# A change to a kernel

A Trainium2 kernel in raw Bass. Each change is traced through the code before it is run; then its result is given, and at the end why.

## The inputs

From the reference program:

~~~python
D_MODEL = 1024
BATCH = 1
SEQ = 256
DEPTH = 1
N_META = 16
RMS_EPS = 1e-6
N_HEADS = 16
HEAD_DIM = 64
ATTN_WIDTH = N_HEADS * HEAD_DIM
ROT_DIM = HEAD_DIM // 4
ROPE_THETA = 500000.0
IDX_HEADS = 8
IDX_DIM = 64
IDX_ROT_DIM = IDX_DIM // 4
TOPK_KEYS_MAX = 256
Q_BLOCK = 128
SSM_INNER = 2 * D_MODEL
SSM_HEAD_DIM = 64
SSM_HEADS = SSM_INNER // SSM_HEAD_DIM
SSM_GROUPS = 4
SSM_STATE = 128
CONV_WIDTH = 4
CONV_CH = SSM_INNER + 2 * SSM_GROUPS * SSM_STATE
CHUNK = 128
N_EXPERTS = 32
TOP_K = 4
EXPERT_FF = D_MODEL
SWIGLU_LIMIT = 7.0
SWIGLU_ALPHA = 1.702
N_BRANCH = 2
IN_SPLITS = (ATTN_WIDTH, ATTN_WIDTH, ATTN_WIDTH, IDX_HEADS * IDX_DIM, IDX_DIM, IDX_HEADS, SSM_INNER, SSM_INNER, SSM_GROUPS * SSM_STATE, SSM_GROUPS * SSM_STATE, SSM_HEADS, N_BRANCH * D_MODEL)
IN_WIDTH = sum(IN_SPLITS)
kernel_name = "hybrid_dsa_ssd_moe_block"
_drawn_inputs = setup_inputs
def setup_inputs(seed: int = 0) -> dict:
    key = jax.random.key(seed)
    ks = jax.random.split(key, 21)
    def nrm(k, shape, scale):
        return jax.random.normal(k, shape, jnp.float32) * scale
    dt0 = jnp.exp(jax.random.uniform(ks[6], (DEPTH, SSM_HEADS), jnp.float32) * (math.log(0.1) - math.log(0.001)) + math.log(0.001))
    return {
        'x': nrm(ks[0], (BATCH, SEQ, D_MODEL), 1.0),
        'meta_tokens': nrm(ks[1], (N_META, D_MODEL), 1.0),
        'norm1_g': 1.0 + nrm(ks[2], (DEPTH, D_MODEL), 0.05),
        'w_in': nrm(ks[3], (DEPTH, D_MODEL, IN_WIDTH), D_MODEL ** -0.5),
        'conv_w': nrm(ks[4], (DEPTH, CONV_WIDTH, CONV_CH), CONV_WIDTH ** -0.5),
        'conv_b': nrm(ks[5], (DEPTH, CONV_CH), 0.02),
        'dt_bias': dt0 + jnp.log(-jnp.expm1(-dt0)),
        'a_log': jnp.log(jax.random.uniform(ks[7], (DEPTH, SSM_HEADS), jnp.float32, 1.0, 16.0)),
        'd_skip': 1.0 + nrm(ks[8], (DEPTH, SSM_HEADS), 0.1),
        'ssm_norm_g': 1.0 + nrm(ks[9], (DEPTH, SSM_INNER), 0.05),
        'w_o_attn': nrm(ks[10], (DEPTH, ATTN_WIDTH, D_MODEL), ATTN_WIDTH ** -0.5),
        'w_o_ssm': nrm(ks[11], (DEPTH, SSM_INNER, D_MODEL), SSM_INNER ** -0.5),
        'w_out': nrm(ks[12], (DEPTH, D_MODEL, D_MODEL), D_MODEL ** -0.5),
        'norm2_g': 1.0 + nrm(ks[13], (DEPTH, D_MODEL), 0.05),
        'w_router': nrm(ks[14], (DEPTH, D_MODEL, N_EXPERTS), D_MODEL ** -0.5),
        'b_router': nrm(ks[15], (DEPTH, N_EXPERTS), 0.01),
        'w_gate_up': nrm(ks[16], (DEPTH, N_EXPERTS, D_MODEL, 2 * EXPERT_FF), D_MODEL ** -0.5),
        'b_gate_up': nrm(ks[17], (DEPTH, N_EXPERTS, 2 * EXPERT_FF), 0.02),
        'w_down': nrm(ks[18], (DEPTH, N_EXPERTS, EXPERT_FF, D_MODEL), EXPERT_FF ** -0.5),
        'b_down': nrm(ks[19], (DEPTH, N_EXPERTS, D_MODEL), 0.02),
        'final_g': 1.0 + nrm(ks[20], (D_MODEL,), 0.05),
    }
def setup_inputs(seed=0):
    import zlib
    import numpy as np
    out = dict(_drawn_inputs(seed))
    spreads = {}
    factors = {'b_gate_up': 5.693, 'b_down': 6.619}
    for name, (base, spread) in spreads.items():
        noise = np.random.default_rng([zlib.crc32(name.encode()), seed]).standard_normal(out[name].shape)
        drawn = base * np.exp(spread * noise) if base else spread * noise
        out[name] = jnp.asarray(drawn.astype(out[name].dtype))
    for name, factor in factors.items():
        out[name] = (out[name] * factor).astype(out[name].dtype)
    return out
~~~

## The kernel

This version passes the check below. Parts that the changes do not touch are left out, as marked.

~~~python
import math
import numpy as np
import concourse.bass as bass
from concourse import mybir
F32 = mybir.dt.float32
BF16 = mybir.dt.bfloat16
I32 = mybir.dt.int32
U32 = mybir.dt.uint32
ALU = mybir.AluOpType
ACT = mybir.ActivationFunctionType
AX = mybir.AxisListType
P = 128
D = 1024
# ... lines 14 to 16 left out
RT = SEQ // P
KD = D // P
# ... lines 19 to 24 left out
SSM_INNER = 2 * D
# ... lines 26 to 30 left out
EXPERTS = 32
TOP_K = 4
FF = D
LIMIT = 7.0
ALPHA = 1.702
EPS = 1e-6
# ... lines 37 to 81 left out
def build(nc, x, meta_tokens, norm1_g, w_in, conv_w, conv_b, dt_bias, a_log, d_skip, ssm_norm_g,
# ... lines 83 to 96 left out
    hrow = mem("hrow", RT * D)[:, :].rearrange("p (t d) -> p t d", t=RT)
# ... lines 98 to 101 left out
    stat = mem("stat", 64)
# ... lines 103 to 118 left out
    def split(ap, a):
        return ap.rearrange("p (a b) -> p a b", a=a)
    early = ssmT.rearrange("p k t -> p (k t)")
    xn = split(early[:, 0:3 * D], 3)
    rows1 = early[:, 3 * D:3 * D + P]
    rows2 = early[:, 3 * D + P:3 * D + 2 * P]
# ... lines 125 to 128 left out
    hmeta = carve(D)
# ... lines 130 to 153 left out
    kraw = split(carve(3 * D), 3)
    qiraw = split(carve(RT * 512), RT)
    gatesT = arena[:, 0:16 * SEQ].rearrange("p (k t) -> p k t", k=16)
    vraw = split(carve(3 * D), 3)
    qraw = split(carve(RT * D), RT)
    attnT = arena[:, 4096 + 3 * D:4096 + 5 * D].rearrange("p (k t) -> p k t", k=KD)
# ... lines 160 to 169 left out
    ao = last_slot[:, 0:RT * D].rearrange("p (t d) -> p t d", t=RT)
# ... lines 171 to 178 left out
    hn2 = split(carve(RT * D), RT)
    carve(2048)
    carve(3 * D)
    hn2T = split(carve(KD * SEQ), KD)
    w_r = split(carve(KD * EXPERTS), KD)
    br_bc = carve(EXPERTS)
    bdn = carve(D)
    gf_bc = carve(D)
    logit, dense_w, routed, posm = (split(carve(2 * EXPERTS), 2) for _ in range(4))
    v8, idxf, e4, w4 = (split(carve(16), 2) for _ in range(4))
    idx8 = split(mem("idx8", 16, U32)[:, :], 2)
    pick = split(carve(2 * 4 * EXPERTS), 2)
    dwT = split(carve(2 * P), 2)
    rstat = carve(16)
    count = carve(EXPERTS)
    flags, seq = carve(96), carve(96)
    n_over_f = carve(1)
    n_over = mem("n_over", 1, I32)
    codes_f = carve(OVERFLOW_MAX)
    codes = mem("codes", OVERFLOW_MAX, I32)
    xe_flat = hnT.rearrange("p k t -> p (k t)")[:, 0:512]
    xe = split(xe_flat, KD)
    actT = hnT.rearrange("p k t -> p (k t)")[:, 512:1024]
    y_sb = hnT.rearrange("p k t -> p (k t)")[:, 1024:1536]
    selT = hnT.rearrange("p k t -> p (k t)")[:, 1536:1792]
    late = ssmT.rearrange("p k t -> p (k t)")
    sel = split(late[:, 0:128], 2)
    selw = split(late[:, 128:384], 2)
# ... lines 207 to 212 stand in the diff
    end = arena.shape[1]
    free_gu = [arena[:, 4096:6144], arena[:, end - 4096:end - 2048], arena[:, end - 2048:end],
               arena[:, 2048:4096],
               arena[:, 7168:9216],
               hrow.rearrange("p t d -> p (t d)")]
    held = {}
    for e, parts in HELD.items():
        for kind, i in parts:
            held[e, kind, i] = [free_gu.pop(0)] if kind == "gu" else [arena[:, 6144:7168], late[:, 3072:4096]]
    held_gu = [key for key in held if key[1] == "gu"]
    held_dn = [key for key in held if key[1] == "dn"]
    PS = nc.alloc_psum_tensor("ps", [P, 8, 512], F32)
    def bank(i):
        return PS[:, i, :]
    def wslot(name):
        n = NB[name] % RING
        return split(weights[:, n * SLOT:(n + 1) * SLOT], KD)
    gu_chunk = [split(weights[:, 0:4 * SLOT], KD)[:, k, :] for k in range(KD)]
    dn_chunk = [weights[:, 4 * SLOT + D * k:4 * SLOT + D * (k + 1)] for k in range(4)] \
        + [last_slot[:, D * k:D * (k + 1)] for k in range(4)]
    def sem(name):
        return nc.alloc_semaphore(name)
    const_in, rows_in, x_in, vec_in, late_in = sem("const_in"), sem("rows_in"), sem("x_in"), sem("vec_in"), sem("late_in")
    slot_in = [sem(f"slot_in{i}") for i in range(RING)]
    cols_ps, cols_ok = sem("cols_ps"), sem("cols_ok")
    sq1, rstd1, xn_ok, xnT_ps, hnT_ok = sem("sq1"), sem("rstd1"), sem("xn_ok"), sem("xnT_ps"), sem("hnT_ok")
    small_ps, small_ok = sem("small_ps"), sem("small_ok")
    zeroed = sem("zeroed")
    dt_dve, dt_act, acs_ps = sem("dt_dve"), sem("dt_act"), sem("acs_ps")
    conv_ps, conv_ok, xbc_ok = sem("conv_ps"), sem("conv_ok"), sem("xbc_ok")
    dve_chain, act_chain, pool_chain = sem("dve_chain"), sem("act_chain"), sem("pool_chain")
    xrow_ps, xrow_ok, bcb_ps, brow_ok, cbm_ok = sem("xrow_ps"), sem("xrow_ok"), sem("bcb_ps"), sem("brow_ok"), sem("cbm_ok")
    abc_ps, arg_ok, exp_ok, decay_ok = sem("abc_ps"), sem("arg_ok"), sem("exp_ok"), sem("decay_ok")
    pool_x = sem("pool_x")
    z_ps, tanh_ok, z_used = sem("z_ps"), sem("tanh_ok"), sem("z_used")
    state_ps, state_ok = sem("state_ps"), sem("state_ok")
    yd_ps, yo_ps, y_read = sem("yd_ps"), sem("yo_ps"), sem("y_read")
    y_ok, ysq_ok, yn_ok, yT_ps, ssmT_ok = sem("y_ok"), sem("ysq_ok"), sem("yn_ok"), sem("yT_ps"), sem("ssmT_ok")
    proj_ps, proj_ok = sem("proj_ps"), sem("proj_ok")
    kmeta_ps, kmeta_ok = sem("kmeta_ps"), sem("kmeta_ok")
    rope_ok = sem("rope_ok")
    turn_ps, turn_ok = sem("turn_ps"), sem("turn_ok")
    idx_ps, relu_ok, relu_used = sem("idx_ps"), sem("relu_ok"), sem("relu_used")
    mask_ok = sem("mask_ok")
    gate_ps, gate_ok, sigm_ok = sem("gate_ps"), sem("gate_ok"), sem("sigm_ok")
    s_ps, s_ok, prob_ok, pT_ps, pTk_ok, pTm_ok, pv_ps, ao_ok = (sem(n) for n in (
        "s_ps", "s_ok", "prob_ok", "pT_ps", "pTk_ok", "pTm_ok", "pv_ps", "ao_ok"))
    aoT_ps, attnT_ok = sem("aoT_ps"), sem("attnT_ok")
    os_ps, os_ok, oa_ps, uT_ok, wo_ps, h2_ok = (sem(n) for n in ("os_ps", "os_ok", "oa_ps", "uT_ok", "wo_ps", "h2_ok"))
    sq2, rstd2, hn2_ok, hn2T_ps = sem("sq2"), sem("rstd2"), sem("hn2_ok"), sem("hn2T_ps")
    logit_ps, negv_ok, e4_ok, dense_ok, route_ps, route_ok = (sem(n) for n in (
        "logit_ps", "negv_ok", "e4_ok", "dense_ok", "route_ps", "route_ok"))
    dwT_ok = sem("dwT_ok")
    bias_in, bias_part, gu_free, dn_free = sem("bias_in"), sem("bias_free"), sem("gu_free"), sem("dn_free")
    gu_in = [sem(f"gu_in{k}") for k in range(KD)]
    held_in = {key: sem("held_in_%d_%s%d" % key) for key in held}
    dn_in = [sem(f"dn_in{k}") for k in range(4)]
    h2T_dve, h2T_act, wr_ok, count_ok = sem("h2T_dve"), sem("h2T_act"), sem("wr_ok"), sem("count_ok")
# ... lines 271 to 278 stand in the diff
            return [(w[:, :, C_KI:C_KI + 72], 0, 72), (w[:, :, C_DT:C_DT + 32], 72, 104)]
        if name[:2] == "OS":
            c, kk = int(name[2]) // 2, int(name[2]) % 2
            w = w_o_ssm[0].rearrange("(k p) n -> p k n", p=P)
            return [(w[:, KD * kk:KD * kk + KD, 512 * c:512 * c + 512], 0, 512)]
        if name[:2] in ("OA", "WO"):
            w = (w_o_attn if name[:2] == "OA" else w_out)[0].rearrange("(k p) n -> p k n", p=P)
            c = int(name[2])
            return [(w[:, :, 512 * c:512 * c + 512], 0, 512)]
        base = {"X": C_X, "Z": C_Z, "K": C_K, "V": C_V, "Q": C_Q, "G": C_GATE}[name[0]]
        at = C_QI if name == "QI" else base + 512 * int(name[1])
        return [(w_in[0].rearrange("(k p) n -> p k n", p=P)[:, :, at:at + 512], 0, 512)]
    def loaded(eng, name):
        n = NB[name]
        uses = sum(2 if BLOCKS[m] == "S" else 1 for m in range(n % RING, n + 1, RING))
        eng.wait_ge(slot_in[n % RING], 16 * uses)
    def used_up(name):
        i = int(name[-1]) if name[-1].isdigit() else 0
        return {"S": (small_ps, 1), "X": (conv_ps, 4 * i + 4), "Z": (z_ps, 2 * i + 2), "K": (kmeta_ps, 1), "V": (kmeta_ps, 1),
                "Q": (proj_ps, 14 if name == "QI" else 10 + 2 * i), "G": (gate_ps, 4 * i + 4), "OS": (os_ps, 4 * (i // 2) + 4),
                "OA": (oa_ps, 4 * i + 4), "WO": (wo_ps, i + 3)}[name if name == "S" else name[:-1]]
    def real(t):
        return slice(N_META + P * t, N_META + P * t + P)
    block = nc.Block()
    with block:
        @block.sync
        def _(sp):
            sp.dma_start(hrow, x[0].rearrange("(t p) d -> p t d", p=P)).then_inc(x_in, 16)
            sp.dma_start(hmeta[0:N_META, :], meta_tokens).then_inc(x_in, 16)
            def load_held(keys):
                for e, kind, i in keys:
                    for part, rows in zip(held[e, kind, i], (2 * i, 2 * i + 1) if kind == "dn" else (i,)):
                        w = w_down if kind == "dn" else w_gate_up
                        sp.dma_start(part, w[0, e, P * rows:P * rows + P, :]).then_inc(held_in[e, kind, i], 16)
            def load_down(e, i):
                src = w_down[0, bass.ds(e, 1), 2 * i * P:(2 * i + 2) * P, :].rearrange("e (k p) n -> p (e k) n", p=P)
                region = weights[:, 4 * SLOT + 2 * D * i:4 * SLOT + 2 * D * (i + 1)] if i < 2 \
                    else last_slot[:, 2 * D * (i - 2):2 * D * (i - 1)]
                sp.dma_start(split(region, 2), src).then_inc(dn_in[i], 16)
# ... lines 318 to 324 stand in the diff
                    sp.dma_start(w_r, w_router[0].rearrange("(k p) n -> p k n", p=P)).then_inc(late_in, 16)
                    sp.dma_start(br_bc, b_router[0].partition_broadcast(P)).then_inc(late_in, 16)
                    sp.dma_start(bdn[0:EXPERTS, :], b_down[0]).then_inc(late_in, 16)
                    sp.dma_start(gf_bc, final_g.partition_broadcast(P)).then_inc(late_in, 16)
                    load_held(held_gu[0:3])
                    load_down(0, 3)
                if n >= RING:
                    sp.wait_ge(*used_up(BLOCKS[n - RING]))
                if name == "X4":
                    sp.wait_ge(hnT_ok, KD)
                    sp.dma_start(bias_raw, b_gate_up[0]).then_inc(bias_in, 16)
                for src, a, b in block_source(name):
                    sp.dma_start(wslot(name)[:, :, a:b], src).then_inc(slot_in[n % RING], 16)
            def load_expert(u, e, peeled=False):
                def place_free(freed, parts, key):
                    ago = 1
                    while peeled and key in HELD.get(u - ago, []):
                        ago += 1
                    sp.wait_ge(freed, (u - ago) * parts + 1 + key[1])
                for k in range(KD):
                    if peeled and ("gu", k) in HELD.get(u, []):
                        continue
                    place_free(gu_free, KD, ("gu", k))
                    load_gate_up(e, k)
                for i in range(4):
                    if not (peeled and ("dn", i) in HELD.get(u, [])):
                        place_free(dn_free, 4, ("dn", i))
                        load_down(e, i)
# ... lines 353 to 367 left out
            sp.wait_ge(scat_ps, 1)
# ... lines 369 to 375 left out
            with sp.If(over > 0):
                sp.wait_ge(codes_ok, 1)
# ... lines 378 to 381 left out
            for t in range(RT):
                sp.wait_ge(out_ok, t + 1)
                sp.dma_start(out[0, P * t:P * t + P, :], final[:, t, :]).then_inc(out_in, 16)
            sp.wait_ge(out_in, 16 * RT)
# ... lines 386 to 418 left out
        def _(pe):
# ... lines 420 to 672 left out
                    pe.wait_ge(uT_ok, m - 1)
                o_proj([(f"OA{m // 4}", k, k) for k in range(KD)], attnT, m, 4 + m % 2, oa_ps)
            pe.wait_ge(uT_ok, 8)
            def out_proj(t, c):
                loaded(pe, f"WO{c}")
                for k in range(KD):
                    mm = pe.matmul(bank(2 * t + c), gatesT[:, k, P * t:P * t + P], wslot(f"WO{c}")[:, k, :],
                                   start=(k == 0), stop=(k == KD - 1))
                mm.then_inc(wo_ps, 1)
            def turn_rows(t):
                pe.wait_ge(h2_ok, 2 * t + 2)
                for k in range(KD):
                    mm = turn(bank(4 + 2 * t + k // 4)[:, P * (k % 4):P * (k % 4) + P], hrow[:, t, P * k:P * k + P])
                mm.then_inc(hn2T_ps, 1)
            def router(t):
                pe.wait_ge(h2T_dve, t + 1)
                pe.wait_ge(h2T_act, t + 1)
                for k in range(KD):
                    mm = pe.matmul(bank(4 + 2 * t)[:, 0:EXPERTS], hn2T[:, k, P * t:P * t + P], w_r[:, k, :],
                                   start=(k == 0), stop=(k == KD - 1))
                mm.then_inc(logit_ps, 1)
            out_proj(0, 0)
            out_proj(0, 1)
            out_proj(1, 0)
            turn_rows(0)
            out_proj(1, 1)
            pe.wait_ge(wr_ok, 1)
# ... lines 700 to 709 stand in the diff
            pe.matmul(bank(6)[:, 32:64], tri_lt, routed[:, 1, :], start=False, stop=True).then_inc(route_ps, 1)
            for t in range(RT):
                mm = pe.matmul(bank(4)[:, 0:32], ones, routed[:, t, :], start=(t == 0), stop=(t == 1))
# ... lines 713 to 718 stand in the diff
                    for c in range(2):
                        pe.matmul(bank(2 * t + c), dwT[0:EXPERTS, t, :], bdn[0:EXPERTS, 512 * c:512 * c + 512],
                                  start=False, stop=False, skip_group_check=True)
            quarters = [(b, a) for b in range(2) for a in range(2)]
            def gather(u):
                pe.wait_ge(hn2_ok, 2)
                pe.wait_ge(sel_ok, u + 1)
                for t in range(RT):
                    for c in range(2):
                        mm = pe.matmul(bank(6)[64 * c:64 * c + 64, :], sel[:, t, :], hn2[:, t, 512 * c:512 * c + 512],
                                       start=(t == 0), stop=(t == RT - 1))
                mm.then_inc(xrow_ps2, 1)
            def turn_tokens(u):
                pe.wait_ge(xrow_sb, u + 1)
                for j in range(4):
                    mm = turn(bank(5)[:, P * j:P * j + P], xrow[:, P * j:P * j + P])
                mm.then_inc(xe_ps, 1)
            def start_bias(u):
                pe.wait_ge(xe_ok, u + 1)
                pe.wait_ge(hot_ok, u + 1)
                for b, a in quarters:
                    mm = pe.matmul(bank(4 + b)[64 * a:64 * a + 64, :], one_expert[0:96, :],
                                   bias_parts[0:96, FF * b + 512 * a:FF * b + 512 * a + 512], start=True, stop=False)
                mm.then_inc(bias_ps, 1)
            def part_of(u, kind, i, peeled):
                if isinstance(u, int) and (u, kind, i) in held:
                    parts = held[u, kind, i]
# ... lines 746 to 756 left out
                        mm = pe.matmul(bank(4 + b)[64 * a:64 * a + 64, :], xe[:, 2 * (k % 4) + k // 4, :],
                                       w[:, FF * b + 512 * a:FF * b + 512 * a + 512], start=False, stop=(k == KD - 1))
                    mm.then_inc(gu_free, 1)
            def turn_selection(u):
                pe.wait_ge(selw_ok, u + 1)
                for t in range(RT):
                    mm = turn(bank(7)[:, P * t:P * t + P], selw[:, t, :])
                mm.then_inc(selT_ps, 1)
            def turn_act(u):
                pe.wait_ge(act_ok, u + 1)
                for j in range(4):
                    mm = turn(bank(4)[:, P * j:P * j + P], act[:, P * j:P * j + P])
                mm.then_inc(actT_ps, 1)
            def down(u, peeled):
                pe.wait_ge(actT_ok, u + 1)
                pe.wait_ge(selT_ok, u + 1)
                for kk in range(KD):
                    a, j = kk // 4, kk % 4
                    if kk % 2 == 0:
                        pair = part_of(u, "dn", kk // 2, peeled) or dn_chunk[kk:kk + 2]
                    for c in range(2):
                        mm = pe.matmul(bank(7)[64 * c:64 * c + 64, :], actT[:, P * j + SLOTS * a:P * j + SLOTS * a + SLOTS],
                                       pair[kk % 2][:, 512 * c:512 * c + 512], start=(kk == 0), stop=(kk == KD - 1))
                    if kk % 2:
                        mm.then_inc(dn_free, 1)
            def scatter(u):
                pe.wait_ge(ysb_ok, u + 1)
                for t in range(RT):
# ... lines 785 to 791 stand in the diff
                start_bias(u)
            def unit(u, ahead, peeled=False):
                gate_up(u, peeled)
                turn_selection(u)
                if ahead:
                    gather(u + 1)
                turn_act(u)
                if ahead:
                    turn_tokens(u + 1)
                down(u, peeled)
                if ahead:
                    start_bias(u + 1)
                scatter(u)
            pe.wait_ge(bias_part, 6)
            pe.wait_ge(count_ok, 1)
            pe.wait_ge(dwT_ok, 1)
            prepare(0)
            with pe.Fori(0, LOOPED) as u:
                unit(u, True)
            for u in range(LOOPED, EXPERTS):
                if u == EXPERTS - 1:
                    down_bias()
                unit(u, u < EXPERTS - 1, peeled=True)
            over = pe.value_load(n_over[0:1, 0:1], min_val=0, max_val=OVERFLOW_MAX)
            with pe.If(over > 0):
                with pe.Fori(0, over) as j:
                    prepare(j + EXPERTS)
                    unit(j + EXPERTS, False, peeled=True)
        @block.scalar
        def _(act_e):
            chain = [0]
            def link(ins):
                chain[0] += 1
                ins.then_inc(act_chain, 1)
                act_e.wait_ge(act_chain, chain[0])
            def act_f(o, i, f, **kw):
                return nc.scalar.activation(o, i, f, **kw)
# ... lines 829 to 837 left out
            act_f(stat[:, 9:10], stat[:, 8:9], ACT.Sqrt)
            act_e.wait_ge(x_in, 32)
            for t in range(3):
                n = P if t < 2 else N_META
                src = hrow[:, t, :] if t < 2 else hmeta[0:n, :]
                i = act_f(xn[0:n, t, :], src, ACT.Square, accum_out=stat[0:n, t:t + 1])
            i.then_inc(sq1, 1)
            act_e.wait_ge(sq1, 2)
            act_f(stat[:, 3:6], stat[:, 3:6], ACT.Sqrt).then_inc(rstd1, 1)
# ... lines 847 to 852 left out
            link(act_f(dt_e, dt_n, ACT.Exp))
            act_e.wait_ge(vec_in, 48)
            act_f(ea_log, bc[:, 1, :], ACT.Exp)
            act_f(dt_l, dt_e, ACT.Ln, bias=ones[:, 0:1]).then_inc(dt_act, 1)
            for j in range(CONV_TILES):
                act_e.wait_ge(conv_ok, j + 1)
                act_f(xbcT[:, j, :], conv_acc[:, j % 3, :], ACT.Silu, bias=convb_col[j]).then_inc(xbc_ok, 1)
# ... lines 860 to 864 left out
            act_f(eacs, acs[:, 0:2, :], ACT.Exp)
            act_f(cdec, acs[:, 3, :], ACT.Exp)
            act_f(wdec, wdec, ACT.Exp).then_inc(dt_act, 1)
            def y_square(g, t):
                act_e.wait_ge(y_ok, 2 * g + t + 1)
                link(act_f(square_junk, yrow[:, t, :], ACT.Square, accum_out=ss_y[:, 2 * (g % 4) + t:2 * (g % 4) + t + 1]))
                act_e.wait_ge(act_chain, chain[0])
                act_f(ss_y[:, 8 + 2 * g + t:9 + 2 * g + t], ss_y[:, 2 * g + t:2 * g + t + 1], ACT.Sqrt,
                      scale=1.0 / 512, bias=stat[:, 8:9]).then_inc(ysq_ok, 1)
            for g in range(GROUPS):
# ... lines 875 to 884 left out
                for t in range(RT):
                    for hf in range(2):
                        act_e.wait_ge(arg_ok, 4 * g + 2 * t + hf + 1)
                        act_f(argm[:, hf, :], argm[:, hf, :], ACT.Exp).then_inc(exp_ok, 1)
# ... lines 889 to 892 left out
                    act_f(tanh_z, bank(7), ACT.Tanh, scale=0.5).then_inc(tanh_ok, 1)
# ... lines 894 to 905 left out
            copy(kraw[0:N_META, 2, 512:D], bank(0)[32:32 + N_META, :])
            copy(vraw[0:N_META, 2, 0:512], bank(0)[64:64 + N_META, :])
            copy(vraw[0:N_META, 2, 512:D], bank(0)[96:96 + N_META, :]).then_inc(kmeta_ok, 1)
# ... lines 909 to 916 left out
            for n in range(8):
# ... lines 918 to 921 left out
                act_f(split(relu_b[:, n % 2, 0:2 * keys], 2), PS[:, 2 * (n % 3):2 * (n % 3) + 2, 0:keys], ACT.Relu, scale=HD ** -0.5).then_inc(relu_ok, 1)
            def gate_copy(m):
                act_e.wait_ge(gate_ps, m + 1)
                copy(gatesT[:, m, :], bank(6 + m % 2)[:, 0:SEQ]).then_inc(gate_ok, 1)
            for m in range(3):
                gate_copy(m)
            for h in range(HEADS):
                act_e.wait_ge(s_ok, h + 1)
                if h >= 2:
                    act_e.wait_ge(pT_ps, h - 1)
                st = head_stat[:, h % 4]
                act_f(prob[:, h % 2, 0:144], sbuf_s[:, h % 2, 0:144], ACT.Exp, scale=HD ** -0.5, bias=st[:, 2:3], accum_out=st[:, 4:5])
                act_f(prob[:, h % 2, 144:416], sbuf_s[:, h % 2, 144:416], ACT.Exp, scale=HD ** -0.5, bias=st[:, 3:4],
                      accum_out=st[:, 5:6]).then_inc(prob_ok, 1)
                if h + 3 < 16:
                    gate_copy(h + 3)
                act_e.wait_ge(pT_ps, h + 1)
                if h >= 2:
                    act_e.wait_ge(pv_ps, h - 1)
                copy(pT_m[0:N_META, h % 2, :], bank(4)[0:N_META, 0:256]).then_inc(pTm_ok, 1)
                copy(pT_k[:, h % 2, :], bank(2 + h % 2)[:, 0:384]).then_inc(pTk_ok, 1)
            act_e.wait_ge(gate_ok, 16)
            act_f(gatesT[:, 8:16, :], gatesT[:, 8:16, :], ACT.Sigmoid).then_inc(sigm_ok, 1)
            act_f(gatesT[:, 0:8, :], gatesT[:, 0:8, :], ACT.Sigmoid).then_inc(sigm_ok, 1)
            for k in range(KD):
                act_e.wait_ge(aoT_ps, k + 1)
                copy(attnT[:, k, :], bank(k % 4)[:, 0:SEQ]).then_inc(attnT_ok, 1)
            def square(t, c):
                act_e.wait_ge(h2_ok, 2 * t + c + 1)
                act_f(junk[2 * t + c], hrow[:, t, 512 * c:512 * c + 512], ACT.Square, accum_out=rstat[:, 2 * t + c:2 * t + c + 1]).then_inc(sq2, 1)
# ... lines 952 to 966 stand in the diff
                i = act_f(e4[:, t, 0:4], v8[:, t, 0:4], ACT.Exp, bias=rstat[:, 8 + t:9 + t], accum_out=rstat[:, 10 + t:11 + t])
            i.then_inc(e4_ok, 1)
            act_f(stat[:, 12:13], stat[:, 8:9], ACT.Sigmoid)
            act_e.wait_ge(route_ps, 2)
            copy(dwT[0:EXPERTS].rearrange("p a b -> p (a b)"), bank(7)[0:EXPERTS, 0:256]).then_inc(dwT_ok, 1)
            def tokens_out(u):
                act_e.wait_ge(xrow_ps2, u + 1)
                copy(xrow, bank(6)).then_inc(xrow_sb, 1)
            def unit(u, ahead):
                act_e.wait_ge(selT_ps, u + 1)
                act_e.wait_ge(scat_ps, u + 1)
                copy(selT, bank(7)[:, 0:256]).then_inc(selT_ok, 1)
                act_e.wait_ge(gmin_ok, u + 1)
                act_f(sig, gmin, ACT.Sigmoid, scale=ALPHA).then_inc(sig_ok, 1)
                if ahead:
                    tokens_out(u + 1)
                act_e.wait_ge(actT_ps, u + 1)
                copy(actT, bank(4)).then_inc(actT_ok, 1)
                act_e.wait_ge(dn_free, u * 4 + 4)
                copy(y_sb, bank(7)).then_inc(ysb_ok, 1)
            tokens_out(0)
            with act_e.Fori(0, LOOPED) as u:
                unit(u, True)
            for u in range(LOOPED, EXPERTS):
                unit(u, u < EXPERTS - 1)
            act_e.wait_ge(route_ok, 1)
            over = act_e.value_load(n_over[0:1, 0:1], min_val=0, max_val=OVERFLOW_MAX)
            with act_e.If(over > 0):
                with act_e.Fori(0, over) as j:
                    tokens_out(j + EXPERTS)
# ... lines 997 to 1008 stand in the diff
            chain = [0]
            def link(ins):
                chain[0] += 1
                ins.then_inc(dve_chain, 1)
                dve.wait_ge(dve_chain, chain[0])
            V.memset(small_t[:, 208:312], 0.0).then_inc(zeroed, 1)
            V.memset(stat[:, 8:9], EPS)
            V.memset(stat[:, 0:6], 1.0).then_inc(zeroed, 1)
            dve.wait_ge(sq1, 1)
            V.tensor_scalar(stat[:, 3:6], stat[:, 0:3], 1.0 / D, EPS, ALU.mult, ALU.add).then_inc(sq1, 1)
            dve.wait_ge(rstd1, 1)
            link(V.reciprocal(stat[:, 3:6], stat[:, 3:6]))
            for t in range(3):
                n = P if t < 2 else N_META
                src = hrow[:, t, :] if t < 2 else hmeta[0:n, :]
                V.tensor_scalar(xn[0:n, t, :], src, stat[0:n, 3 + t:4 + t], None, ALU.mult).then_inc(xn_ok, 1)
            dve.wait_ge(cols_ps, 1)
            V.tensor_copy(cols1[:, :], bank(0)[:, 0:P])
            V.tensor_copy(cols2[:, :], bank(0)[:, P:P + 24]).then_inc(cols_ok, 1)
            dve.wait_ge(cols_ok, 1)
            for k in range(KD):
                dve.wait_ge(xnT_ps, k + 1)
                V.tensor_scalar(hnT[:, k, :], bank(k)[:, 0:T_ALL], g1_col[k], None, ALU.mult).then_inc(hnT_ok, 1)
            dve.wait_ge(small_ok, 1)
            dve.wait_ge(vec_in, 48)
            link(V.tensor_tensor(dt_x, small[:, :, 72:104], bc[:, 0, :].unsqueeze(1).broadcast_to([P, 3, 32]), ALU.add))
            V.scalar_tensor_tensor(out=dt_n, in0=dt_x, scalar=-1.0, in1=dt_x, op0=ALU.mult, op1=ALU.min).then_inc(dt_dve, 1)
            def conv(j):
# ... lines 1037 to 1041 left out
                for back in range(1, CONV_W):
                    i = V.scalar_tensor_tensor(out=ca[:, back:], in0=ps[:, 0:T_ALL - back], scalar=conv_col[3 - back][j],
                                               in1=ca[:, back:], op0=ALU.mult, op1=ALU.add)
# ... lines 1045 to 1047 left out
            for j in range(CONV_TILES):
                conv(j)
                if j == 1:
                    dve.wait_ge(dt_act, 1)
                    V.scalar_tensor_tensor(out=dtv, in0=dt_x, scalar=0.0, in1=dt_l, op0=ALU.max, op1=ALU.add).then_inc(dt_dve, 1)
# ... lines 1053 to 1080 left out
            def y_sum(g, t):
                hs = slice(GH * g, GH * g + GH)
                dve.wait_ge(tanh_ok, 2 * g + t + 1)
                V.scalar_tensor_tensor(out=gated, in0=tanh_z, scalar=1.0, in1=bank(7), op0=ALU.add, op1=ALU.mult).then_inc(z_used, 1)
# ... lines 1085 to 1089 left out
                i = V.tensor_tensor(yrow[:, t, :], yrow[:, t, :], bank(6), ALU.add)
# ... lines 1091 to 1093 left out
                link(V.tensor_tensor(yrow[:, t, :], yrow[:, t, :], xsk[:, t, :], ALU.add))
# ... lines 1095 to 1097 left out
            def y_norm(g):
                for t in range(RT):
                    dve.wait_ge(ysq_ok, 2 * g + t + 1)
                    r = ss_y[:, 8 + 2 * g + t:9 + 2 * g + t]
                    link(V.reciprocal(r, r))
# ... lines 1103 to 1108 left out
            for g in range(GROUPS):
# ... lines 1110 to 1123 left out
                V.tensor_tensor(prev[:, 1, :], prev[:, 1, :], bank(2), ALU.add).then_inc(state_ok, 1)
# ... lines 1125 to 1128 left out
            def rope(v, tiles, n_heads, tab):
# ... lines 1130 to 1139 left out
                V.tensor_tensor(b, tmp[2], tmp[3], ALU.add).then_inc(rope_ok, 1)
# ... lines 1141 to 1156 left out
            for t in range(RT):
                keys = P * (t + 1)
                for i in range(4):
                    dve.wait_ge(relu_ok, n + 1)
                    for o in range(2):
# ... lines 1162 to 1165 left out
                        else:
                            j = V.scalar_tensor_tensor(out=score[:, t, 0:keys], in0=r, scalar=w, in1=score[:, t, 0:keys],
                                                       op0=ALU.mult, op1=ALU.add)
# ... lines 1169 to 1174 left out
            for t in range(RT):
# ... lines 1176 to 1178 left out
                link(V.tensor_tensor(work[:, t, keys - P:keys], score[:, t, keys - P:keys], cst("causal_neg"), ALU.add))
# ... lines 1180 to 1202 left out
            def head_scores(h):
# ... lines 1204 to 1207 left out
                link(V.tensor_tensor(s, bank(h % 2)[:, 0:416], amask, ALU.add))
# ... lines 1209 to 1211 left out
            def head_out(h):
                dve.wait_ge(prob_ok, h + 1)
                st = head_stat[:, h % 4]
                link(V.reciprocal(st[:, 6:8], st[:, 4:6]))
# ... lines 1216 to 1223 left out
                    head_scores(h + 1)
                if h:
                    head_out(h - 1)
            head_out(HEADS - 1)
            dve.wait_ge(sigm_ok, 1)
            for m in range(8):
                dve.wait_ge(os_ps, m + 1)
                V.tensor_tensor(gatesT[:, 8 + m, :], bank(6 + m % 2)[:, 0:SEQ], gatesT[:, 8 + m, :], ALU.mult).then_inc(os_ok, 1)
            dve.wait_ge(sigm_ok, 2)
            dve.wait_ge(os_ok, 8)
            for m in range(8):
                dve.wait_ge(oa_ps, m + 1)
                link(V.tensor_tensor(gatesT[:, m, :], bank(4 + m % 2)[:, 0:SEQ], gatesT[:, m, :], ALU.mult))
                V.tensor_tensor(gatesT[:, m, :], gatesT[:, m, :], gatesT[:, 8 + m, :], ALU.add).then_inc(uT_ok, 1)
            def residual(t, c):
                dve.wait_ge(wo_ps, 2 * t + c + 1)
                V.tensor_tensor(hrow[:, t, 512 * c:512 * c + 512], bank(2 * t + c), hrow[:, t, 512 * c:512 * c + 512], ALU.add)\
                 .then_inc(h2_ok, 1)
            def rows_turned(t):
                dve.wait_ge(hn2T_ps, t + 1)
                V.tensor_copy(hn2T[:, 0:4, P * t:P * t + P], split(bank(4 + 2 * t), 4)).then_inc(h2T_dve, 1)
            dve.wait_ge(late_in, 64)
            V.tensor_tensor(w_r, w_r, g2_cols.unsqueeze(2).broadcast_to([P, KD, EXPERTS]), ALU.mult).then_inc(wr_ok, 1)
            residual(0, 0)
            residual(0, 1)
            residual(1, 0)
            rows_turned(0)
# ... lines 1251 to 1258 stand in the diff
            for t in range(RT):
                j = V.scalar_tensor_tensor(out=logit[:, t, :], in0=bank(4 + 2 * t)[:, 0:EXPERTS], scalar=rstat[:, 6 + t:7 + t],
                                           in1=br_bc, op0=ALU.mult, op1=ALU.add)
            link(j)
            for t in range(RT):
                j = V.max(v8[:, t, :], logit[:, t, :])
            link(j)
            V.tensor_scalar(rstat[:, 8:10], v8[:, :, 0:1].rearrange("p a b -> p (a b)"), -1.0, None, ALU.mult).then_inc(negv_ok, 1)
            for t in range(RT):
                j = V.max_index(idx8[:, t, :], v8[:, t, :], logit[:, t, :])
            link(j)
            link(V.tensor_copy(idxf, idx8))
            pick4 = pick.rearrange("p t (i e) -> p t i e", i=TOP_K)
            link(V.tensor_tensor(pick4, cst("experts").unsqueeze(1).unsqueeze(1).broadcast_to([P, 2, TOP_K, EXPERTS]),
                                 idxf[:, :, 0:TOP_K].unsqueeze(3).broadcast_to([P, 2, TOP_K, EXPERTS]), ALU.is_equal))
            dve.wait_ge(e4_ok, 1)
            link(V.reciprocal(rstat[:, 10:12], rstat[:, 10:12]))
            link(V.tensor_tensor(w4[:, :, 0:4], e4[:, :, 0:4], rstat[:, 10:12].unsqueeze(2).broadcast_to([P, 2, 4]), ALU.mult))
            link(V.tensor_tensor(pick4, pick4, w4[:, :, 0:TOP_K].unsqueeze(3).broadcast_to([P, 2, TOP_K, EXPERTS]), ALU.mult))
            link(V.tensor_reduce(dense_w, pick.rearrange("p t (i e) -> p t e i", i=TOP_K), AX.X, ALU.add))
            V.tensor_scalar(routed, dense_w, 0.0, None, ALU.is_gt).then_inc(dense_ok, 1)
            for t in range(RT):
                V.tensor_scalar(hn2[:, t, :], hrow[:, t, :], rstat[:, 6 + t:7 + t], None, ALU.mult).then_inc(hn2_ok, 1)
            dve.wait_ge(route_ps, 1)
            dve.wait_ge(dense_ok, 1)
            link(V.scalar_tensor_tensor(out=posm, in0=split(bank(6)[:, 0:64], 2), scalar=UNROUTED, in1=routed, op0=ALU.add, op1=ALU.mult))
            link(V.tensor_scalar(posm, posm, UNROUTED, None, ALU.subtract))
            def slot_ids(b):
# ... lines 1287 to 1298 left out
            def unit(u, e, b, ahead):
# ... lines 1300 to 1311 left out
                V.scalar_tensor_tensor(out=upc, in0=upc, scalar=1.0, in1=gmin, op0=ALU.add, op1=ALU.mult).then_inc(upg_ok, 1)
# ... lines 1313 to 1318 left out
            dve.wait_ge(route_ps, 2)
            V.tensor_copy(count[0:1, :], bank(4)[0:1, 0:32]).then_inc(count_ok, 1)
            dve.wait_ge(count_ok, 1)
            link(V.tensor_tensor(split(flags[0:1, :], 3), count[0:1, :].unsqueeze(1).broadcast_to([1, 3, EXPERTS]),
                                 split(cst("thresholds")[0:1, :], 3), ALU.is_gt))
            link(V.tensor_reduce(n_over_f[0:1, :], flags[0:1, :], AX.X, ALU.add))
            V.tensor_copy(n_over[0:1, :], n_over_f[0:1, :]).then_inc(route_ok, 1)
            dve.wait_ge(route_ok, 1)
            tokens_in(0)
            with dve.Fori(0, LOOPED) as u:
                unit(u, u, None, True)
            for u in range(LOOPED, EXPERTS):
                unit(u, u, None, u < EXPERTS - 1)
            over = dve.value_load(n_over[0:1, 0:1], min_val=0, max_val=OVERFLOW_MAX)
            with dve.If(over > 0):
                link(V.tensor_tensor_scan(seq[0:1, :], ones[0:1, 0:96], flags[0:1, :], 0.0, ALU.mult, ALU.add))
                link(V.tensor_tensor(seq[0:1, :], seq[0:1, :], flags[0:1, :], ALU.mult))
                link(V.tensor_scalar(seq[0:1, :], seq[0:1, :], 1.0, None, ALU.subtract))
                link(V.tensor_tensor(one_hot[0:1], seq[0:1, :].unsqueeze(1).broadcast_to([1, OVERFLOW_MAX, 96]),
                                     cst("turns")[0:1, :].unsqueeze(2).broadcast_to([1, OVERFLOW_MAX, 96]), ALU.is_equal))
                link(V.tensor_tensor(one_hot[0:1], one_hot[0:1], cst("codes")[0:1, :].unsqueeze(1).broadcast_to([1, OVERFLOW_MAX, 96]), ALU.mult))
                link(V.tensor_reduce(codes_f[0:1, :], one_hot[0:1], AX.X, ALU.add))
                V.tensor_copy(codes[0:1, :], codes_f[0:1, :]).then_inc(codes_ok, 1)
                dve.wait_ge(codes_ok, 1)
                with dve.Fori(0, over) as j:
                    jj = nc.s_assert_within(j, 0, OVERFLOW_MAX - 1)
                    code = dve.value_load(codes[0:1, bass.ds(jj, 1)], min_val=0, max_val=4 * EXPERTS - 1)
                    select(jj + EXPERTS, code % EXPERTS, code // EXPERTS)
# ... lines 1347 to 1365 stand in the diff
def kernel(**inputs):
    import numpy as _np
    import concourse.bacc as _bacc
    from concourse import mybir as _mybir
    from concourse.bass_utils import run_bass_kernel_spmd as _run
    nc = _bacc.Bacc("TRN2", target_bir_lowering=False, num_devices=1)
    arrays, args = {}, []
    for name in _INS:
        a = _np.ascontiguousarray(inputs[name])
        arrays[f"in_{name}_dram"] = a
        args.append(nc.dram_tensor(f"in_{name}_dram", a.shape, _mybir.dt.from_np(a.dtype), kind="ExternalInput").ap())
    args.append(nc.dram_tensor("out_dram", (1, SEQ, D), _mybir.dt.float32, kind="ExternalOutput").ap())
    build(nc, *args)
    r = _run(nc, [arrays], core_ids=[0])
    return r.results[0]["out_dram"]
~~~

## The check

Each version is built for the chip and then run in the instruction-level simulator with its race detector on. The run must end, and the outputs must be finite and agree with the reference within bounds. A version can fail by a data race, a semaphore race, a deadlock, NaN or inf, wrong values, a read of memory that it has not written, or a refusal by the build. The simulator fills memory that was never written with NaN and refuses most reads of bytes that still belong to an earlier tile. The race detector takes semaphore waits and drains, with what follows from them, as order. Queue order serves between TensorE's matmuls and transposes, except in the row-tile case below; on another engine it does not order a compute instruction's write after an earlier compute instruction's read, whatever the distance. It also counts as data races, when nothing orders them, two engines on one PSUM bank and 32-partition quadrant, reads included; two matmuls from different row tiles of one tiling mode into one bank and quadrant; and two Pool instructions in which different Q7 cores both read or both write the same 16 partitions, the cores being counted from each operand's start partition. A wait on an engine's compute instruction covers its earlier compute instructions. Most reads of SBUF or PSUM bytes last written under another tensor's name are refused, padding included.

## Change 1, to the kernel above

~~~diff
--- before.py
+++ after.py
@@ -207,6 +207,7 @@
     gmin, sig, upc, act = (late[:, 512 + 512 * i:1024 + 512 * i] for i in range(4))
     xrow = late[:, 2560:3072]
     one_hot = split(late[:, 2560:2560 + 96 * OVERFLOW_MAX], OVERFLOW_MAX)
+    junk2 = [split(late[:, D * t:D * t + D], 2) for t in range(RT)]
     junk = [late[:, 512 * n:512 * n + 512] for n in range(4)]
     one_expert = carve(SLOTS // 2).bitcast(BF16)
     final = split(arena[:, 4096:4096 + RT * D], RT)
@@ -271,8 +272,8 @@
     hot_ok, bias_ps, xrow_ps2, xrow_sb, selw_ok = (sem(n) for n in ("hot_ok", "bias_ps", "xrow_ps2", "xrow_sb", "selw_ok"))
     sel_ok, selT_ps, selT_ok, xe_ps, xe_ok, gu_ps, gmin_ok, upc_ok, upg_ok, sig_ok, act_ok = (sem(n) for n in (
         "sel_ok", "selT_ps", "selT_ok", "xe_ps", "xe_ok", "gu_ps", "gmin_ok", "upc_ok", "upg_ok", "sig_ok", "act_ok"))
-    actT_ps, actT_ok, y_ps, ysb_ok, scat_ps = sem("actT_ps"), sem("actT_ok"), sem("y_ps"), sem("ysb_ok"), sem("scat_ps")
-    codes_ok, sum_ok, sq3, out_ok, out_in = sem("codes_ok"), sem("sum_ok"), sem("sq3"), sem("out_ok"), sem("out_in")
+    actT_ps, actT_ok, ysb_ok, scat_ps, scat_top_ps = sem("actT_ps"), sem("actT_ok"), sem("ysb_ok"), sem("scat_ps"), sem("scat_top_ps")
+    codes_ok, sq3, root3, rstd3, out_ok, out_in = sem("codes_ok"), sem("sq3"), sem("root3"), sem("rstd3"), sem("out_ok"), sem("out_in")
     def block_source(name):
         if name == "S":
             w = w_in[0].rearrange("(k p) n -> p k n", p=P)
@@ -318,7 +319,7 @@
             def load_gate_up(e, k):
                 sp.dma_start(gu_chunk[k], w_gate_up[0, bass.ds(e, 1), k * P:(k + 1) * P, :].rearrange("e p n -> (e p) n")).then_inc(gu_in[k], 16)
             for n, name in enumerate(BLOCKS):
-                if name == "X1":
+                if name == "X0":
                     sp.wait_ge(rows_in, 80)
                 if name == "OA1":
                     sp.wait_ge(ao_ok, HEADS)
@@ -700,10 +701,11 @@
             router(0)
             turn_rows(1)
             router(1)
-            for t in range(RT):
+            def open_sums(t):
                 for c in range(2):
                     mm = pe.matmul(bank(2 * t + c), ident, hrow[:, t, 512 * c:512 * c + 512], start=True, stop=False, skip_group_check=True)
-            mm.then_inc(scat_ps, 1)
+                return mm
+            open_sums(0)
             pe.wait_ge(dense_ok, 1)
             pe.matmul(bank(6)[:, 0:32], tri_lt, routed[:, 0, :], start=True, stop=True)
             pe.matmul(bank(6)[:, 32:64], ones, routed[:, 0, :], start=True, stop=False)
@@ -713,6 +715,7 @@
             for t in range(RT):
                 mm = turn(bank(7)[0:EXPERTS, P * t:P * t + P], dense_w[:, t, :])
             mm.then_inc(route_ps, 1)
+            open_sums(1).then_inc(scat_ps, 1)
             def down_bias():
                 pe.wait_ge(dwT_ok, 1)
                 for t in range(RT):
@@ -785,7 +788,7 @@
                     for c in range(2):
                         mm = pe.matmul(bank(2 * t + c), selT[64 * c:64 * c + 64, P * t:P * t + P], y_sb[64 * c:64 * c + 64, :],
                                        start=False, stop=False, skip_group_check=True)
-                mm.then_inc(scat_ps, 1)
+                    mm.then_inc(scat_ps if t else scat_top_ps, 1)
             def prepare(u):
                 gather(u)
                 turn_tokens(u)
@@ -952,15 +955,15 @@
             def rows_turned(t):
                 act_e.wait_ge(hn2T_ps, t + 1)
                 copy(hn2T[:, 4:8, P * t:P * t + P], split(bank(5 + 2 * t), 4)).then_inc(h2T_act, 1)
+            act_f(stat[:, 10:11], stat[:, 8:9], ACT.Sqrt)
             square(0, 0)
             square(0, 1)
             rows_turned(0)
             square(1, 0)
             square(1, 1)
-            act_f(stat[:, 10:11], stat[:, 8:9], ACT.Sqrt)
             rows_turned(1)
             act_e.wait_ge(rstd2, 1)
-            act_f(rstat[:, 6:8], rstat[:, 6:8], ACT.Sqrt).then_inc(rstd2, 1)
+            act_f(rstat[:, 6:8], rstat[:, 6:8], ACT.Sqrt, scale=1.0 / D, bias=stat[:, 8:9]).then_inc(rstd2, 1)
             act_f(stat[:, 11:12], stat[:, 8:9], ACT.Exp)
             act_e.wait_ge(negv_ok, 1)
             for t in range(RT):
@@ -997,12 +1000,11 @@
                     unit(j + EXPERTS, False)
                     act_e.wait_ge(scat_ps, j + EXPERTS + 2)
             act_f(stat[:, 13:14], stat[:, 8:9], ACT.Sqrt)
-            act_e.wait_ge(scat_ps, EXPERTS + 1)
-            for n in range(4):
-                i = act_f(junk[n], bank(n), ACT.Square, accum_out=rstat[:, n:n + 1])
-            i.then_inc(sq3, 1)
-            act_e.wait_ge(sq3, 2)
-            act_f(rstat[:, 6:8], rstat[:, 6:8], ACT.Sqrt).then_inc(sq3, 1)
+            for t in range(RT):
+                act_e.wait_ge(*((scat_ps, EXPERTS + 1) if t else (scat_top_ps, EXPERTS)))
+                act_f(junk2[t], PS[:, 2 * t:2 * t + 2, :], ACT.Square, accum_out=rstat[:, t:t + 1]).then_inc(sq3, 1)
+                act_e.wait_ge(sq3, t + 1)
+                act_f(rstat[:, 2 + t:3 + t], rstat[:, t:t + 1], ACT.Sqrt, scale=1.0 / D, bias=stat[:, 8:9]).then_inc(root3, 1)
         @block.vector
         def _(dve):
             V = nc.vector
@@ -1251,8 +1253,7 @@
             residual(1, 1)
             rows_turned(1)
             dve.wait_ge(sq2, 4)
-            link(V.tensor_tensor(rstat[:, 6:8], rstat[:, 0:4:2], rstat[:, 1:4:2], ALU.add))
-            V.tensor_scalar(rstat[:, 6:8], rstat[:, 6:8], 1.0 / D, EPS, ALU.mult, ALU.add).then_inc(rstd2, 1)
+            V.tensor_tensor(rstat[:, 6:8], rstat[:, 0:4:2], rstat[:, 1:4:2], ALU.add).then_inc(rstd2, 1)
             dve.wait_ge(rstd2, 2)
             link(V.reciprocal(rstat[:, 6:8], rstat[:, 6:8]))
             dve.wait_ge(logit_ps, 2)
@@ -1347,19 +1348,12 @@
                     tokens_in(jj + EXPERTS)
                     unit(jj + EXPERTS, code % EXPERTS, code // EXPERTS, False)
                     dve.wait_ge(scat_ps, jj + EXPERTS + 2)
-            dve.wait_ge(scat_ps, EXPERTS + 1)
-            dve.wait_ge(sq3, 1)
-            V.tensor_tensor(rstat[:, 4:6], rstat[:, 0:4:2], rstat[:, 1:4:2], ALU.add).then_inc(sum_ok, 1)
-            dve.wait_ge(sum_ok, 1)
-            V.tensor_scalar(rstat[:, 6:8], rstat[:, 4:6], 1.0 / D, EPS, ALU.mult, ALU.add).then_inc(sq3, 1)
-            dve.wait_ge(sq3, 3)
-            V.reciprocal(rstat[:, 8:10], rstat[:, 6:8]).then_inc(sq3, 1)
-            dve.wait_ge(sq3, 4)
-            for t in range(RT):
-                for c in range(2):
-                    j = V.scalar_tensor_tensor(out=final[:, t, 512 * c:512 * c + 512], in0=bank(2 * t + c), scalar=rstat[:, 8 + t:9 + t],
-                                               in1=gf_bc[:, 512 * c:512 * c + 512], op0=ALU.mult, op1=ALU.mult)
-                j.then_inc(out_ok, 1)
+            for t in range(RT):
+                dve.wait_ge(root3, t + 1)
+                V.reciprocal(rstat[:, 4 + t:5 + t], rstat[:, 2 + t:3 + t]).then_inc(rstd3, 1)
+                dve.wait_ge(rstd3, t + 1)
+                V.scalar_tensor_tensor(out=split(final[:, t, :], 2), in0=PS[:, 2 * t:2 * t + 2, :], scalar=rstat[:, 4 + t:5 + t],
+                                       in1=split(gf_bc, 2), op0=ALU.mult, op1=ALU.mult).then_inc(out_ok, 1)
 _INS = ["x", "meta_tokens", "norm1_g", "w_in", "conv_w", "conv_b", "dt_bias", "a_log", "d_skip", "ssm_norm_g",
         "w_o_attn", "w_o_ssm", "w_out", "norm2_g", "w_router", "b_router", "w_gate_up", "b_gate_up",
         "w_down", "b_down", "final_g"]
~~~

### Trace

1. The hunks in order.
   - `junk2`: two 1024-wide views of `late[:, 0:2048]`.
   - Semaphores: `y_ps` and `sum_ok` go; `scat_top_ps`, `root3` and `rstd3` come.
   - SP: the `rows_in` 80 wait moves from block X1 to X0.
   - PE: the opening matmuls for t=1 (banks 2, 3) and the first `scat_ps` increment move behind the routing matmuls.
   - PE scatter: t=0 increments `scat_top_ps`, t=1 increments `scat_ps`.
   - ACT norm 2: the Sqrt warm-up moves up, and the real Sqrt takes scale and bias.
   - ACT tail: one two-bank Square and one Sqrt per t.
   - DVE norm 2: one add replaces the add and the scale.
   - DVE tail: a reciprocal and a two-bank product per t.

2. SP at X0. Could the wait starve its own producer? SP issues hrow and hmeta, then enters the block loop; its printed lines never increment `rows_in`, so another queue does. That issuing code is left out. The old wait already demanded 80 before X1, and the printed early consumers (`cols_ps`, `cols1`) are parameter rows. Nothing printed makes those loads depend on X0. No cycle is visible.

3. `open_sums(0)` writes banks 0 and 1 from hrow t=0. Its neighbour `turn_rows(1)` waited `h2_ok` 4, so all four residual reads of banks 0..3 and all hrow writes are finished. `open_sums(1)` comes later on the same engine and inherits that. Between the two calls PE writes banks 6, 4 and 7 only. A start=True clears bits only in its own bank and written quadrants, as the Trainium skill's PSUM page says, so banks 0 and 1 keep their set bits.

4. Can hrow be overwritten before the delayed `open_sums(1)` reads it? The last `free_gu` region is hrow. SP has `sp.wait_ge(scat_ps, 1)`, and value 1 is now attached to t=1,c=1, the last hrow matmul. The increment moved together with the read. The earlier loads into `held_gu[0:3]` use the first three regions, not hrow.

5. Does the later value 1 close a cycle? PE needs `dense_ok` before it. DVE reaches `dense_ok` through `logit_ps`, `rstd2`, `e4_ok` and `sq2`, none waiting on `scat_ps`; ACT's route to `e4_ok` does not either. The router weights, bdn and `gf_bc` are loaded in the SP block loop ahead of that wait. It closes for the printed lines.

6. Counts of `scat_ps`. After opening: 1. Expert 0 gives 1+1=2, expert 15 gives 17, expert 31 gives 33 = EXPERTS+1. ACT's `scat_ps >= u+1` still means that scatter u-1 is complete on both halves, because t=1 follows t=0. An overflow turn j gives j+34, matching `j + EXPERTS + 2`. `scat_top_ps`: no opening increment, 1 after expert 0, 16 after expert 15, 32 after expert 31 = EXPERTS. Each semaphore has PE alone as incrementer.

7. If overflow turns run, `scat_top_ps` 32 was met long before. Could ACT then read banks 0 and 1 early? Inside that branch ACT waits `scat_ps, j + EXPERTS + 2` each turn, which covers t=0 and t=1 of that turn. After the last turn nothing more is written. `down_bias()` runs before unit 31, so it too precedes both final waits.

8. Early tail access at t=0. ACT reads banks 0 and 1 while PE may still run scatter t=1 into banks 2 and 3: separate banks. `scat_top_ps` sits on c=1 of t=0, and the TensorE page has matmuls complete in program order, so c=0 in bank 0 is covered. The scatter row tiles c=0 and c=1 target different banks, as before.

9. DVE against ACT at the tail. DVE reads banks 0 and 1 after `root3` 1, which ACT raises after waiting for its own Square (`sq3` 1). ACT may then read banks 2 and 3 while DVE is in 0 and 1: no shared bank. DVE enters 2 and 3 after `root3` 2, after ACT's second Square. No collision.

10. Scratch under `junk2[0]`: late 0:1024 holds sel, selw and gmin; `junk2[1]` holds sig and upc. Could scatter t=1 still need any of these? It reads `selT` and `y_sb`, both in hnT. PE's reads of sel and selw precede scatter 31 on its queue. gmin, sig and upc feed act; PE's `act_ok` wait precedes `turn_act` and the scatter. So every earlier reader and writer is behind value 32. The weight part in late starts at 3072, outside.

11. `final` is arena 4096:6144, also a held gate/up region. DVE writes `final[:, 0, :]` once `root3` is 1, now possibly during scatter t=1. PE's gate/up reads of expert 31 are earlier than scatter t=0, and scatter t=1 does not read arena. SP sends each half only after `out_ok` t+1.

12. Statistics columns. t=0: Square writes rstat 0, a wait follows, Sqrt writes rstat 2, reciprocal writes rstat 4, `rstd3` 1. t=1: columns 1, 3, 5. Can ACT's write of column 2 meet DVE's old read of `rstat[:, 0:4:2]`? That add increments `rstd2`, and ACT waited for it. ACT's own earlier writes of columns 0..3 are ordered through `sq2` and then `rstd2`. DVE reading 2 while ACT writes 1 or 3 touches different bytes. Self-waits on `sq3` and `rstd3` cover both same-engine reads of fresh values.

13. Arithmetic. sqrt(sum/1024 + EPS) is what ACT gives with `scale=1.0 / D` and bias `stat[:, 8:9]`, set to EPS and already serving in `y_square`. In norm 2, DVE adds 0+1 and 2+3 through the strided slices, increments `rstd2` to 1; ACT raises it to 2; DVE's reciprocal waits 2. The removed link guarded only the removed instruction. The moved Sqrt warm-up writes an otherwise idle column 10.

14. Operand forms. `PS[:, 2t:2t+2, :]` is [128, 2, 512] fp32, 1024 elements, below the ScalarE page's 4K PSUM free limit; the relu line already reads two banks with this form. Does the accumulator sum both banks? The ScalarE tables page says it adds along the free dimension, and both dims are free here. The final product has one PSUM input, with `gf_bc` split to [128, 2, 512]; half c matches bank 2t+c.

15. Removed names: no printed line still uses `y_ps` or `sum_ok`. The semaphore count grows by one, with roughly 150 in sight against the 256 on the core, of which some are reserved.

16. Weighing: no fault follows from printed lines. The riskiest new access is ACT's Square on banks 0 and 1 with `junk2[0]` written while scatter t=1 is in flight; `act_e.wait_ge(scat_top_ps, EXPERTS)` together with separate banks closes it. Residual doubt lies in the unseen producer of `rows_in` and in the accumulator over a two-dim input. The forecast is a pass.

Verdict before the run: it passes the check (chance of passing: 87 in 100).

### Result

The version passed the check.

## Why change 1 passed

A near version deadlocked:

~~~text
DeadlockException: Deadlock detected!
simulate(): machine quiescent with 8 timeline(s) still parked — deadlock:
  Core 0: DVE waits for an instruction of its own.
  The program has branches, so an instruction said to be still to come may never run.
  Core 0: DVE is stuck at I-5012 (TensorScalarPtr, kernel.py:1354): dve_chain (Sem126) is 206 and must be >= 212. DVE I-5014 (Reciprocal, kernel.py:1353) would add 1, but comes 1 instruction after this wait, on the same engine.
  Core 0: SP is stuck at I-507 (DMACopy, kernel.py:385): out_ok (Sem244) is 0 and must be >= 1. DVE I-5012 (TensorScalarPtr, kernel.py:1354) would add 1, but DVE is stuck at it; 1 more instruction would add to it.
[cut]
~~~

From that version to this one:

~~~diff
--- before.py
+++ after.py
@@ -274,5 +274,5 @@
         "sel_ok", "selT_ps", "selT_ok", "xe_ps", "xe_ok", "gu_ps", "gmin_ok", "upc_ok", "upg_ok", "sig_ok", "act_ok"))
     actT_ps, actT_ok, ysb_ok, scat_ps, scat_top_ps = sem("actT_ps"), sem("actT_ok"), sem("ysb_ok"), sem("scat_ps"), sem("scat_top_ps")
-    codes_ok, sq3, root3, out_ok, out_in = sem("codes_ok"), sem("sq3"), sem("root3"), sem("out_ok"), sem("out_in")
+    codes_ok, sq3, root3, rstd3, out_ok, out_in = sem("codes_ok"), sem("sq3"), sem("root3"), sem("rstd3"), sem("out_ok"), sem("out_in")
     def block_source(name):
         if name == "S":
@@ -1351,5 +1351,6 @@
             for t in range(RT):
                 dve.wait_ge(root3, t + 1)
-                link(V.reciprocal(rstat[:, 4 + t:5 + t], rstat[:, 2 + t:3 + t]))
+                V.reciprocal(rstat[:, 4 + t:5 + t], rstat[:, 2 + t:3 + t]).then_inc(rstd3, 1)
+                dve.wait_ge(rstd3, t + 1)
                 V.scalar_tensor_tensor(out=split(final[:, t, :], 2), in0=PS[:, 2 * t:2 * t + 2, :], scalar=rstat[:, 4 + t:5 + t],
                                        in1=split(gf_bc, 2), op0=ALU.mult, op1=ALU.mult).then_inc(out_ok, 1)
~~~

The tail after `with dve.If(over > 0):` is where this could most easily have broken. `link` adds one to the Python count `chain[0]` for every call while the program is built, taken branch or not. The branch prints six direct `link(...)` calls: scan, multiply, subtract, `is_equal`, multiply and reduce. When `over` is 0, none of their increments happens.

The near version used `link(V.reciprocal(...))` after that branch. Its message says `dve_chain` is 206 and must be at least 212: short by six, the number of those skipped links. The first reciprocal had already added its one. The only DVE instruction named that would add more, the second reciprocal, stands behind the wait. `out_ok` stays 0 and SP parks with it.

Here `V.reciprocal(...).then_inc(rstd3, 1)` and `dve.wait_ge(rstd3, t + 1)` count 1 and 2 on a semaphore that the branch never touches, so the target is right on either path. The kernel before the change used `sum_ok` and `sq3` there, also outside the chain. The rule comes from the code's `link` and the message. On ACT the tail likewise waits on `sq3`, not on `act_chain`. The overflow path itself is likely not run, since the shortfall is all six.

On a chip. No chip run of this version is shown, and a pass in the simulator leaves that open.

The trace in hindsight. The forecast was right. Step 12 came closest to the deciding place: it accepted `rstd3` as the self-wait, but never asked why it is a separate semaphore or how `chain[0]` stands after an untaken `If`. Step 16 therefore named the early Square on banks 0 and 1 as the riskiest access. That access is real and its reasons hold, but the near version broke elsewhere.

The result settles step 2's doubt about the left-out producer of `rows_in` for this run, and step 14's doubt about the two-bank accumulator within the check's bounds. In step 15 the net growth of one recounts correctly: two names go, three come. The message's `Sem244` for `out_ok` shows that ids already lie close to 256.

To carry over. When a wait is added or moved behind a runtime branch, check whether its target comes from a counter that the build also advanced inside the branch. On a run that skips the branch, that target is unreachable if every further increment stands behind the wait, as in the near version, and a semaphore used only outside the branch keeps the count exact.
